# A change to a kernel

A Trainium2 kernel in raw Bass. Each change is traced through the code before it is run; then its result is given, and at the end why.

## The inputs

From the reference program:

~~~python
D_MODEL = 2048
BATCH = 1
SEQ = 512
DEPTH = 1
CHUNK = 64
N_MEM = 256
RMS_EPS = 1e-5
NEG_INF = -1e30
A_HEAD_DIM = 64
A_WIDTH = D_MODEL // 4
A_HEADS = A_WIDTH // A_HEAD_DIM
A_PREV_CHUNKS = 8
A_MAX_REL = 128
B_HEAD_DIM = 64
B_WIDTH = D_MODEL // 2
B_HEADS = B_WIDTH // B_HEAD_DIM
B_LORA_W = 64
B_LORA_A = 64
B_LORA_V = 32
B_LORA_G = 160
B_GN_EPS = 64e-5
C_HEAD_DIM = 64
C_WIDTH = D_MODEL // 4
C_HEADS = C_WIDTH // C_HEAD_DIM
C_KV_HEADS = 2
C_KV_WIDTH = C_KV_HEADS * C_HEAD_DIM
C_WINDOW = 128
C_PREV_CHUNKS = C_WINDOW // CHUNK - 1
T5_BUCKETS = 32
T5_MAX_DIST = 128
MIX_WIDTH = A_WIDTH + B_WIDTH + C_WIDTH
X_HEADS = 4
X_HEAD_DIM = 128
X_WIDTH = X_HEADS * X_HEAD_DIM
D_FF = 4 * D_MODEL
B_SHIFT_SIZES = (B_WIDTH, B_WIDTH, B_WIDTH, B_LORA_W, B_LORA_A, B_LORA_G)
B_SHIFT_WIDTH = sum(B_SHIFT_SIZES)
B_SHIFT_SPLITS = [int(i) for i in np.cumsum(B_SHIFT_SIZES)[:-1]]
B_OFF = 3 * A_WIDTH
C_OFF = B_OFF + B_SHIFT_WIDTH
~~~

The reference program's inputs, by name, type and shape:

~~~text
x: float32 [1, 512, 2048]
mem: float32 [1, 256, 2048]
norm_mix: float32 [1, 2048]
w_in: float32 [1, 2048, 5664]
w_vres_down: float32 [0, 2048, 32]
w_out: float32 [1, 2048, 2048]
a_rel_bias: float32 [1, 257, 8]
rwkv_mu: float32 [1, 3360]
rwkv_mu_vres: float32 [0, 32]
rwkv_w0: float32 [1, 1024]
rwkv_w_up: float32 [1, 64, 1024]
rwkv_a0: float32 [1, 1024]
rwkv_a_up: float32 [1, 64, 1024]
rwkv_v0: float32 [0, 1024]
rwkv_v_up: float32 [0, 32, 1024]
rwkv_g_up: float32 [1, 160, 1024]
rwkv_k_k: float32 [1, 1024]
rwkv_k_a: float32 [1, 1024]
rwkv_r_k: float32 [1, 16, 64]
rwkv_ln_w: float32 [1, 1024]
rwkv_ln_b: float32 [1, 1024]
c_sinks: float32 [1, 8]
t5_bias: float32 [32, 8]
norm_x: float32 [1, 2048]
norm_mem: float32 [1, 2048]
x_wq: float32 [1, 2048, 512]
x_wk: float32 [1, 2048, 512]
x_wv: float32 [1, 2048, 512]
x_wo: float32 [1, 512, 2048]
norm_mlp: float32 [1, 2048]
mlp_w1: float32 [1, 2048, 8192]
mlp_w2: float32 [1, 8192, 2048]
norm_final: float32 [2048]
~~~

## The kernel

This version passes the check below. Parts that the changes do not touch are left out, as marked.

~~~python
from contextlib import ExitStack
import numpy as np
import concourse.bass as bass
from concourse import mybir
F32 = mybir.dt.float32
F32R = mybir.dt.float32r
ALU = mybir.AluOpType
ACT = mybir.ActivationFunctionType
P = 128
SEQ, D, N_MEM, D_FF = 512, 2048, 256, 8192
TT = SEQ // P
KT = D // P
L = 64
NC = SEQ // L
PAIRS = 8
A_TILES = 12
C_TILES = 6
QKV = A_TILES + C_TILES
UNITS = 8
RAW = 4
LORA_W, PAIR_W, REST_W = 288, 384, 512
SPL_IN, SPL = 3, 2
SPLIT_W = max(SPL_IN * 2 * PAIR_W, SPL * 2 * REST_W)
G_C = 1
G_PAIR = G_C + C_TILES // 3
G_A = G_PAIR + PAIRS
G_IN = G_A + A_TILES // 3
# ... lines 28 to 41 left out
MU_R, MU_K, MU_V, W0, A0, K_K, K_A, R_K, N_PRM = range(9)
HALF_W0, HALF_A0, ONE_MINUS_KA = range(3)
LEVELS = [2, 4, 8, 16]
B = 32
def hybrid_layer(nc, x, x_turned, mem_turned, gains, w_lora, w_pairs, w_rest, w_down, pair_prm, fin_prm, gup_tail, lora_mu,
                 a_line, c_line, sinks, norm_final, out):
    top = ExitStack()
    with top:
        def alloc(stack):
            return lambda name, shape, dt=F32: stack.enter_context(nc.sbuf_tensor(name, shape, dt))
# ... lines 52 to 57 left out
        w_hi = sb("w_hi", [P, SPLIT_W], F32R)
        w_lo = sb("w_lo", [P, SPLIT_W], F32R)
# ... lines 60 to 67 left out
        scr_y = nc.dram_tensor("scr_y", (PAIRS, P, SEQ), F32).ap()
        scr_qkv = nc.dram_tensor("scr_qkv", (QKV // 3, 3, P, SEQ), F32).ap()
        lay1, lay2, lay3 = ExitStack(), ExitStack(), ExitStack()
        s1 = alloc(lay1)
        x_t = s1("x_t", [P, KT, SEQ])
        x_sq = s1("x_sq", [P, 4, SEQ])
        x_sum = s1("x_sum", [P, SEQ])
        lay1.close()
        s2 = alloc(lay2)
        rr, kk_, vv = s2("r_s", [P, SEQ]), s2("k_s", [P, SEQ]), s2("v_s", [P, SEQ])
# ... lines 78 to 89 stand in the diff
        g_pad = s2("g_pad", [P, NC, L + 1])
        g_last = s2("g_last", [P, 2, NC])
        z_s, u_s = s2("z_s", [P, L]), s2("u_s", [P, L])
        st_s, st_g = s2("state", [P, 2, L]), s2("state_decayed", [P, L])
        prm, prm2 = s2("prm", [P, N_PRM + P]), s2("prm2", [P, 3])
        fprm, gup2 = s2("fprm", [P, 2 + P]), s2("gup2", [P, P])
# ... lines 96 to 102 stand in the diff
        s2("gap_b", [P, 5 * L])
        pad = [s2(f"pad{i}", [P, 1 + SEQ]) for i in range(3)]
        bonus_v = s2("bonus_v", [P, 3, SEQ])
        cen2 = s2("cen2", [P, L])
        bonv = [bonus_v[:, i, :] for i in range(3)]
        m128 = bonus_v[:, :, :].rearrange("p a b -> p (a b)")[:, 0:10 * P].rearrange("p (i n) -> p i n", n=P)
        lay2.close()
        s3 = alloc(lay3)
        h = s3("h", [P, TT, D])
        m_tmp = ExitStack()
        s5 = alloc(m_tmp)
# ... lines 114 to 141 left out
        x_tmp.close()
        s6 = alloc(lay3)
        xq_t = s6("xq_t", [P, 4, SEQ])
        xv_tok = s6("xv_tok", [P, 2, 512])
        x_zero = s6("x_zero", [P, N_MEM])
        x_s, x_p, x_pT = s6("x_s", [P, 2, N_MEM]), s6("x_p", [P, 4, N_MEM]), s6("x_pT", [P, 2, N_MEM])
        x_c = s6("x_c", [P, 4, 4])
        relu_t = s6("relu_t", [P, 2, SEQ])
        inv_row = diag[:, :, :].rearrange("p a b -> p (a b)")
        lay3.close()
        s = {n: sem(n) for n in """
# ... lines 153 to 163 stand in the diff
            f_done r_done raw_done s_ready mh_done ml_done
            t_ready op_hi op_split op_used op_evac squares_done last_done last_root
            out_ready out_scaled out_stored
            """.split()}
        xt_in = [sem(f"xt_in{u}") for u in range(UNITS)]
        w_landed = [sem(f"w_landed{i}") for i in range(RAW)]
        b_landed = [sem(f"b_landed{i}") for i in range(4)]
        def part(c):
            return slice(c * L, (c + 1) * L)
        HALF = (slice(0, L), slice(L, P))
# ... lines 174 to 182 left out
        def bank(b):
            return ps[:, b, :]
# ... lines 185 to 192 left out
        def col(buf, i):
            return buf[:, i:i + 1]
# ... lines 195 to 199 left out
        def rest_slot(buf, u):
            return buf[:, u % SPL * 2 * REST_W:(u % SPL + 1) * 2 * REST_W]
# ... lines 202 to 240 left out
            return buf[:, slot, :, :].rearrange("p k n -> p (k n)")
        def att_steps(v):
            if v < 4:
                return []
# ... lines 245 to 251 stand in the diff
            return (0, P) if i == 0 else (P * (i - 1), 2 * P)
        def unit_of(n):
            t, i = n // 4, n % 4
            return (("A", t, i) + a_window(i)) if t < 4 else (("C", t, i) + c_window(i))
# ... lines 256 to 339 left out
        def _(pool):
            steps = [0]
            def step(ins):
                steps[0] += 1
                ins.then_inc(s["pool_step"], 1)
                pool.wait_ge(s["pool_step"], steps[0])
# ... lines 346 to 351 left out
            pool.dma_start(prm[:, :], pair_prm[0]).then_inc(s["prm_in"], 16)
# ... lines 353 to 368 left out
            for i, b in enumerate(LEVELS):
                level(m128[:, 3 + i, :], b)
            for dst, src in ((mk_up, 0), (mk_upi, 1)):
                for hf in HALF:
                    step(nc.gpsimd.tensor_copy(dst[hf, :], m128[hf, src, hf]))
            for k in range(4):
                rows = block_rows(k)
                step(nc.gpsimd.tensor_copy(eye_b[rows, :], ident[rows, rows]))
                step(nc.gpsimd.tensor_copy(mk_1[rows, :], m128[rows, 2, rows]))
                for i in range(len(LEVELS)):
                    step(nc.gpsimd.tensor_copy(mk_lev[rows, i, :], m128[rows, 3 + i, rows]))
# ... lines 380 to 390 stand in the diff
                step(nc.gpsimd.memset(pad[i][:, 0:1], 0.0))
            step(nc.gpsimd.memset(g_pad[:, :, 0:1], 1.0))
            pool.sem_inc(s["consts"], 1)
            for g in range(G_C, G_IN):
                (q, elem), _, (f, fin) = stages(g)
# ... lines 396 to 401 stand in the diff
                    pool.wait_ge(s["fprm_in"], 32 * (f + 1))
                    step(nc.gpsimd.tensor_scalar(yc[:, :], yc[:, :], col(fprm, 0), col(fprm, 1), ALU.mult, ALU.add))
                    step(nc.gpsimd.tensor_tensor(yc[:, :], yc[:, :], bonv[f % 3][:, :], ALU.add))
                    pool.wait_ge(s["gate_ev"], f + 1)
                    nc.gpsimd.tensor_tensor(yc[:, :], yc[:, :], gs[:, :], ALU.mult).then_inc(s["y_fin"], 1)
                    pool.wait_ge(s["y_fin"], f + 1)
                    pool.dma_start(scr_y[f], yc[:, :]).then_inc(s["y_stored"], 16)
                    if f < PAIRS - 1:
# ... lines 410 to 418 stand in the diff
                b, _ = qkv_block(g)
                if b is not None and g < G_IN - 1:
                    pool.wait_ge(s["in_evac"], 3 * (g + 1))
                    for m in range(3):
                        pool.dma_start(scr_qkv[b, m], pad[m][:, 1:1 + SEQ]).then_inc(s["qkv_stored"], 16)
            pool.dma_start(sink[:, :], sinks.to_broadcast([P, 8])).then_inc(s["sink_in"], 16)
            for t in range(8):
# ... lines 426 to 430 left out
                for half in range(2):
# ... lines 432 to 452 left out
                    if n == 7:
                        pool.wait_ge(s["y_lo"], PAIRS)
# ... lines 455 to 465 left out
        def _(act):
            def copy(dst, src, scale=1.0):
                return nc.scalar.activation(dst, src, ACT.Copy, scale=scale)
            def hi(slot, landed, dst, used):
                act.wait_ge(w_landed[slot], 16 * landed)
                if used is not None:
                    act.wait_ge(s["w_used"], used)
                copy(dst, w_raw[:, slot, 0:dst.shape[-1]]).then_inc(s["w_hi_done"], 1)
# ... lines 474 to 479 left out
            def square_sum(t, j, src, junk):
                nc.scalar.activation(junk, src, ACT.Square, accum_out=ssq[:, t, j:j + 1])
                act.drain()
# ... lines 483 to 486 left out
            def load_tables(func):
                nc.scalar.activation(tiny[:, :], ident[:, 0:1], func)
                act.drain()
# ... lines 490 to 494 left out
            def gained_hi(kt, gidx, dst, src):
                copy(dst[:, kt, :], src[:, kt, :], scale=gain[:, gidx, kt:kt + 1]).then_inc(s["norm_hi"], 1)
# ... lines 497 to 500 left out
            def squared(j, kt, dst, src):
                if kt >= 4:
                    act.wait_ge(s["sum_ready"], KT * j + kt - 3)
                nc.scalar.activation(dst[:, kt % 4, :], src[:, kt, :], ACT.Square).then_inc(s["sq_ready"], 1)
# ... lines 505 to 507 left out
            def turned_hi(k, nb, gidx, tile):
                for kt in range(4 * nb, 4 * nb + 4):
                    act.wait_ge(s["tr_mm"], KT * (k - 2) + kt + 1)
                    copy(tile(kt), bank(turn_bank(k, kt)), scale=gain[:, gidx, kt:kt + 1]).then_inc(s["norm_hi"], 1)
# ... lines 512 to 519 left out
                x_hi(n)
                hi_in(n)
            mem_hi = mid_hi[:, :, :].rearrange("p a (b n) -> p (a b) n", n=N_MEM)
            def position(p, g):
                (q, elem), _, (f, fin) = stages(g)
# ... lines 525 to 530 stand in the diff
                if p == 0 and elem:
                    act.wait_ge(s["small_prm"], q + 1)
                    act.wait_ge(s["zw_mm"], q + 1)
                    nc.scalar.activation(sg[:, :], bank(4), ACT.Tanh, scale=0.5,
                                         bias=col(prm2, HALF_W0)).then_inc(s["zw_ev"], 1)
                    act.wait_ge(s["za_mm"], q + 1)
                    nc.scalar.activation(aa[:, :], bank(5), ACT.Tanh, scale=0.5,
# ... lines 538 to 549 stand in the diff
                    copy(v_tok[par][:, :], bank(3)).then_inc(s["vtok_ev"], 1)
                if p == 4 and elem:
                    act.wait_ge(s["cum_ready"], q + 1)
                    nc.scalar.activation(g_pad[:, :, 1:1 + L], chunks(cs), ACT.Exp, scale=-LOGW).then_inc(s["g_ready"], 1)
                    nc.scalar.activation(g_inv[:, :], cs[:, :], ACT.Exp, scale=LOGW).then_inc(s["g_ready"], 1)
                if p == 5 and fin:
                    act.wait_ge(s["gate_mm"], f + 1)
                    copy(gs[:, :], bank(5)).then_inc(s["gate_ev"], 1)
                if p == 6 and elem:
                    act.wait_ge(s["ss_max"], q + 1)
                    nc.scalar.activation(pad[1][:, 1:1 + SEQ], pad[1][:, 1:1 + SEQ], ACT.Sqrt).then_inc(s["ss_sqrt"], 1)
                if p == 7 and fin:
                    act.wait_ge(s["var_eps"], f + 1)
                    nc.scalar.activation(ysq[:, :], ysq[:, :], ACT.Sqrt).then_inc(s["var_sqrt"], 1)
                if p == 7 and elem:
                    load_tables(ACT.Exp)
                if p == 9 and elem:
                    act.wait_ge(s["ktok_mm"], q + 1)
                    copy(k_tok[par][:, :], bank(3)).then_inc(s["ktok_ev"], 1)
                if p == 13 and elem:
                    act.wait_ge(s["btok_mm"], q + 1)
                    copy(b_tok[par][:, :], bank(3)).then_inc(s["btok_ev"], 1)
                if p in (14, 16, 18, 20) and elem:
                    lv = (p - 14) // 2
                    act.wait_ge(s["xT_mm"], V_PER_PAIR * q + lv + 1)
                    copy(inv_b[:, :], ps[:, 5, NC * B:]).then_inc(s["xT_ev"], 1)
            for g in range(G_IN):
                _, (c, chain), (f, fin) = stages(g)
                if fin:
                    act.wait_ge(s["y_mm"], f + 1)
                    if f:
                        act.wait_ge(s["y_stored"], 16 * f)
                    copy(yc[:, :], bank(7)).then_inc(s["y_ev"], 1)
                for u in range(UNITS):
# ... lines 584 to 593 left out
                    if g == 1 and u == 0:
                        act.wait_ge(s["lora_shift"], 1)
                        nc.scalar.activation(lora[0:L, 0, :], lora[0:L, 0, :], ACT.Tanh).then_inc(s["lora_act"], 1)
                        nc.scalar.activation(lora[:, 1:3, :], lora[:, 1:3, :], ACT.Tanh, scale=0.5).then_inc(s["lora_act"], 1)
                    if chain:
                        act.wait_ge(s["z_mm"], NC * c + u + 1)
                        copy(z_s[:, :], ps[:, 6, 0:L]).then_inc(s["z_ev"], 1)
                    position(3 * u, g)
                    if chain:
                        act.wait_ge(s["u_mm"], NC * c + u + 1)
# ... lines 604 to 610 stand in the diff
                if n:
                    act.wait_ge(s["o_mm"], n)
                copy(att_pT[:, half, 0:keys], ps[:, 6, 0:keys]).then_inc(s["pT_ev"], 1)
            def att_exp(n, half):
                kind, t, i, key0, keys = unit_of(n)
# ... lines 616 to 622 left out
            def att_step(st):
# ... lines 624 to 629 left out
                if n >= 0 and n % 4 == 3:
                    t = n // 4
                    act.wait_ge(s["o_mm"], n + 1)
                    copy(act_hi[:, t if t < 4 else t + 8, :], bank(7)).then_inc(s["o_hi"], 1)
            act.wait_ge(s["sink_in"], 16)
            for g in range(G_XK, G_XQ):
                for u in range(UNITS):
# ... lines 637 to 643 left out
                    if 4 <= v < 4 + PAIRS:
                        act.wait_ge(s["y_landed"], 16 * PAIRS)
# ... lines 646 to 666 left out
            for st in range(16 + 3):
                n = st
                if n < 16:
# ... lines 670 to 672 left out
                    nc.scalar.activation(x_p[:, n % 4, :], x_s[:, n % 2, :], ACT.Exp, bias=x_c[:, n % 4, 1:2],
                                         scale=rq[:, 0, n % 4:n % 4 + 1],
# ... lines 675 to 770 left out
        def _(dve):
            V = nc.vector
            def lo(n, slot, dst, high):
                dve.wait_ge(s["w_hi_done"], n + 1)
                V.tensor_tensor(dst, w_raw[:, slot, 0:dst.shape[-1]], high.bitcast(F32),
                                ALU.subtract).then_inc(s["w_split"], 1)
# ... lines 777 to 807 left out
            def gained_lo(k, kt, gidx, dst_hi, dst_lo, src):
                dve.wait_ge(s["norm_hi"], KT * k + kt + 1)
                V.scalar_tensor_tensor(dst_lo[:, kt, :], src[:, kt, :], gain[:, gidx, kt:kt + 1],
                                       dst_hi[:, kt, :].bitcast(F32), ALU.mult, ALU.subtract).then_inc(s["norm_lo"], 1)
# ... lines 812 to 815 left out
            def turned_lo(k, nb, gidx, tile_hi, tile_lo):
                for kt in range(4 * nb, 4 * nb + 4):
                    dve.wait_ge(s["norm_hi"], KT * k + kt + 1)
                    V.scalar_tensor_tensor(tile_lo(kt), bank(turn_bank(k, kt)), gain[:, gidx, kt:kt + 1],
                                           tile_hi(kt).bitcast(F32), ALU.mult, ALU.subtract).then_inc(s["norm_lo"], 1)
# ... lines 821 to 829 left out
            T1, T2 = pad[0][:, 1:1 + SEQ], pad[1][:, 1:1 + SEQ]
            ka_col, rk_col, kk_col = col(prm, K_A), col(prm, R_K), col(prm, K_K)
            def masked(dst, b, m):
                return V.tensor_tensor(chunks(dst), ps[:, b, :].rearrange("p (c t) -> p c t", c=NC),
                                       over_chunks(m), ALU.mult)
            mem_hi = mid_hi[:, :, :].rearrange("p a (b n) -> p (a b) n", n=N_MEM)
            mem_lo = mid_lo[:, :, :].rearrange("p a (b n) -> p (a b) n", n=N_MEM)
            def position(p, g):
                (q, elem), _, (f, fin) = stages(g)
# ... lines 839 to 844 stand in the diff
                if p == 0 and elem:
                    dve.wait_ge(s["prm_in"], 16 * (q + 1))
                    V.tensor_scalar(prm2[:, 0:2], prm[:, W0:W0 + 2], 0.5, None, ALU.mult)
                    V.tensor_scalar(prm2[:, 2:3], ka_col, -1.0, 1.0, ALU.mult, ALU.add).then_inc(s["small_prm"], 1)
                    dve.wait_ge(s["in_evac"], 3 * (q + G_PAIR + 1))
                    for dst, src in zip((rr, kk_, vv), pad):
                        V.tensor_tensor(dst[:, :], src[:, 0:SEQ], src[:, 1:1 + SEQ], ALU.subtract)
                if p == 1 and elem:
                    dve.drain()
                    for i, (dst, src) in enumerate(zip((rr, kk_, vv), pad)):
                        last = V.scalar_tensor_tensor(dst[:, :], dst[:, :], col(prm, MU_R + i), src[:, 1:1 + SEQ],
                                                      ALU.mult, ALU.add)
                    last.then_inc(s["shifted"], 1)
                if p == 2 and elem:
                    dve.wait_ge(s["zw_ev"], q + 1)
                    V.tensor_scalar(sg[:, :], sg[:, :], 0.5, 0.5, ALU.mult, ALU.add)
                    dve.wait_ge(s["za_ev"], q + 1)
                    V.tensor_scalar(aa[:, :], aa[:, :], 0.5, 0.5, ALU.mult, ALU.add)
                if p == 3 and elem:
# ... lines 864 to 869 stand in the diff
                if p == 5 and fin:
                    dve.wait_ge(s["var_mm"], f + 1)
                    V.tensor_scalar(ysq[:, :], bank(3), GN_EPS, None, ALU.add).then_inc(s["var_eps"], 1)
                if p == 5 and elem:
                    dve.drain()
# ... lines 875 to 886 stand in the diff
                if p == 8 and elem:
                    V.reciprocal(T2[:, SEQ // 2:], T2[:, SEQ // 2:])
                    dve.drain()
                    V.scalar_tensor_tensor(kkn[:, :], kk_[:, :], kk_col, T2, ALU.mult, ALU.mult)
                if p == 8 and elem:
                    dve.drain()
                    V.scalar_tensor_tensor(chunks(aT[par]), chunks(kkn), -1.0, g_pad[:, :, 0:L],
                                           ALU.mult, ALU.mult).then_inc(s["ab_ready"], 1)
                if p == 9 and elem:
                    V.tensor_tensor(aa[:, :], aa[:, :], kkn[:, :], ALU.mult)
                if p == 10 and elem:
                    dve.drain()
                    V.tensor_tensor(aa[:, :], aa[:, :], g_inv[:, :], ALU.mult).then_inc(s["bt_ready"], 1)
                if p == 10 and elem:
                    dve.wait_ge(s["bon_mm"], q + 1)
                    if q >= 3:
                        dve.wait_ge(s["y_fin"], q - 2)
                    V.tensor_tensor(bonv[q % 3][:, :], bank(5), vv[:, :], ALU.mult).then_inc(s["bon_ev"], 1)
                if p == 11 and elem:
                    dve.wait_ge(s["mak_mm"], q + 1)
                    masked(makT[par], 4, mk_up[:, :]).then_inc(s["mak_ev"], 1)
                    dve.wait_ge(s["mrk_mm"], q + 1)
                    masked(mrkT[par], 5, mk_upi[:, :]).then_inc(s["mrk_ev"], 1)
# ... lines 910 to 916 stand in the diff
                    dve.drain()
                    V.tensor_tensor(packed_chunks(inv[:, :]), packed_chunks(inv[:, :]), over_chunks(eye_b[:, :]),
                                    ALU.add).then_inc(s["inv_init"], 1)
                if p == 13 and fin:
                    dve.wait_ge(s["var_sqrt"], f + 1)
                    V.reciprocal(ysq[:, :], ysq[:, :]).then_inc(s["rstd_ready"], 1)
                if p >= 14 and p % 2 == 0 and elem:
                    lv = (p - 14) // 2
                    dve.wait_ge(s["t_mm"], T_PER_PAIR * q + lv + 1)
                    if lv < len(LEVELS):
                        V.tensor_tensor(packed_chunks(t_lev[:, :]), packed_chunks(ps[:, 4, 0:NC * B]),
                                        over_chunks(mk_lev[:, lv, :]), ALU.mult).then_inc(s["t_ev"], 1)
                    else:
                        V.tensor_copy(t_lev[:, :], ps[:, 4, 0:NC * B]).then_inc(s["t_ev"], 1)
                        dve.wait_ge(s["xT_mm"], V_PER_PAIR * q + lv + 1)
                        masked(invT[par], 3, mk_upi[:, :]).then_inc(s["xT_ev"], 1)
                    if lv == 0:
                        dve.wait_ge(s["mrb_mm"], q + 1)
                        masked(mrbT[par], 3, mk_upi[:, :]).then_inc(s["mrb_ev"], 1)
                if p >= 15 and p % 2 == 1 and elem:
                    lv = (p - 15) // 2
                    if lv < len(LEVELS):
                        dve.wait_ge(s["x_mm"], X_PER_PAIR * q + lv + 1)
                        V.tensor_tensor(inv[:, :], inv[:, :], ps[:, 5, 0:NC * B], ALU.add).then_inc(s["x_ev"], 1)
# ... lines 941 to 946 left out
            def evacuate(g, m):
# ... lines 948 to 951 left out
                if m == 0:
# ... lines 953 to 958 left out
                    else:
                        dve.wait_ge(s["bon_ev"], g - G_PAIR)
# ... lines 961 to 964 left out
            for g in range(G_IN):
                _, (c, chain), _ = stages(g)
                for u in range(UNITS):
# ... lines 968 to 978 left out
                    if g == 1 and u == 0:
# ... lines 980 to 986 left out
                        dve.drain()
# ... lines 988 to 995 left out
                    if chain and u:
                        dve.drain()
                        V.tensor_scalar(st_g[:, :], st_s[:, u % 2, :], g_last[:, c % 2, u:u + 1], None, ALU.mult)
                    for third in range(3):
                        if chain and third == 2 and u < NC - 1:
                            dve.wait_ge(s["s_mm"], (NC - 1) * c + u + 1)
                            dst, gl = st_s[:, (u + 1) % 2, :], g_last[:, c % 2, u:u + 1]
                            if u == 0:
                                V.tensor_scalar(dst, ps[:, 6, 2 * L:3 * L], gl, None, ALU.mult).then_inc(s["s_ev"], 1)
                            else:
                                dve.drain()
# ... lines 1007 to 1015 stand in the diff
                if kind == "C":
                    V.tensor_tensor(att_c[:, j, 2:3], att_c[:, j, 2:3], att_c[:, j, 3:4], ALU.add)
                    dve.drain()
                V.reciprocal(att_c[:, j, 0:1], att_c[:, j, 2:3])
                dve.drain()
# ... lines 1021 to 1046 left out
            def att_out_lo(st):
                n = st - 1
                if n >= 0 and n % 4 == 3:
# ... lines 1050 to 1052 left out
                    V.tensor_tensor(act_lo[:, mt, :], bank(7), act_hi[:, mt, :].bitcast(F32),
                                    ALU.subtract).then_inc(s["o_lo"], 1)
# ... lines 1055 to 1113 left out
            for st in range(16 + 3):
                n = st
                if n < 16:
# ... lines 1117 to 1119 left out
                    V.tensor_tensor_reduce(out=x_s[:, n % 2, :], in0=ps[:, n % 2, 0:N_MEM], in1=x_zero[:, :],
                                           scale=1.0, scalar=-3e38, op0=ALU.add, op1=ALU.max,
# ... lines 1122 to 1143 left out
            def up_lo(c, u):
                lo(UNITS * (G_MLP + c) + u, u % RAW, rest_slot(w_lo, u), rest_slot(w_hi, u))
# ... lines 1146 to 1176 left out
            def op_add(c, n):
# ... lines 1178 to 1181 left out
                for t in range(2):
                    dst = h[:, 2 * i + t, cols]
                    V.tensor_tensor(dst, dst, bank(2 * SET_OF[n] + t), ALU.add).then_inc(s["op_evac"], 1)
# ... lines 1185 to 1192 left out
            def sum_low(c, a, high, sums_read):
                dve.wait_ge(s["mh_done"], 7 * c + high)
# ... lines 1195 to 1198 left out
                V.tensor_tensor(quarter(*low_of(a)), quarter(sums, a), quarter(sum_hi, a).bitcast(F32),
                                ALU.subtract).then_inc(s["ml_done"], 1)
            def mlp_body(c, last=False):
                op_lo(c - 1, 0)
                sum_low(c - 1, A11, 1, 0)
                token_sums(c - 1)
# ... lines 1205 to 1222 stand in the diff
                            last_weight_sum(c - 1, 1)
                    if pair == 5:
                        rectified(c, 0)
                        rectified(c, 1)
                    up_lo(c + (pair + 4) // UNITS, (pair + 4) % UNITS)
# ... lines 1228 to 1236 left out
            for u in range(UNITS):
# ... lines 1238 to 1245 left out
                if u == 5:
                    dve.wait_ge(s["row_mm"], 3)
                    V.tensor_copy(inv_row, bank(0)).then_inc(s["op_evac"], 2)
# ... lines 1249 to 1289 left out
        def _(pe):
            mm = nc.tensor.matmul
# ... lines 1292 to 1317 left out
            def diagonal_grams(b, lhsT, rhs):
                for c in range(NC):
                    for k in (0, 2, 1, 3):
                        hf, cols = HALF[k // 2], block_cols(c, k)
                        last = mm(ps[block_rows(k), b, packed(c)], lhsT[hf, cols], rhs[hf, cols], start=True, stop=True)
                return last
# ... lines 1324 to 1343 left out
            def corner_t(b):
                for c in range(NC):
                    for k in (0, 2):
                        last = mm(ps[block_rows(k + 1), b, packed(c)], m_abT[block_rows(k), block_cols(c, k + 1)],
                                  inv[block_rows(k), packed(c)], start=True, stop=True)
                return last
            def corner_x(b, whole):
                for c in range(NC):
                    for k in (0, 2):
                        rows, cols = block_rows(k + 1), block_cols(c, k + 1)
# ... lines 1354 to 1360 stand in the diff
                if g == 0 and p == 21:
                    row_of_sums(0, x_sum[:, :], 3, SEQ)
                if p == 0 and elem:
                    pe.wait_ge(s["prm_in"], 16 * (q + 1))
# ... lines 1365 to 1368 left out
                    mm(bank(4), prm[0:L, N_PRM:], lora[0:L, 0, :], start=True, stop=True).then_inc(s["zw_mm"], 1)
                    mm(bank(5), prm[L:P, N_PRM:], lora[L:P, 0, :], start=True, stop=True).then_inc(s["za_mm"], 1)
                if p == 3 and elem:
                    pe.wait_ge(s["shifted"], q + 1)
                    if q:
# ... lines 1374 to 1390 stand in the diff
                if p == 8 and elem:
                    pe.wait_ge(s["bon_in"], q + 1)
# ... lines 1393 to 1399 stand in the diff
                    if fin:
                        pe.wait_ge(s["var_eps"], f + 1)
                    to_tokens(3, kk_dec).then_inc(s["ktok_mm"], 1)
                if p == 10 and elem:
                    pe.wait_ge(s["ab_ready"], q + 1)
                    pe.wait_ge(s["ss_max"], q + 1)
                    grams(4, kk_dec, aT[par]).then_inc(s["mak_mm"], 1)
                if p == 11 and elem:
                    pe.wait_ge(s["bon_ev"], q + 1)
                    grams(5, kk_dec, rT[par]).then_inc(s["mrk_mm"], 1)
# ... lines 1410 to 1416 stand in the diff
                    pe.wait_ge(s["ktok_ev"], q + 1)
                    to_tokens(3, aa).then_inc(s["btok_mm"], 1)
                if p >= 14 and p % 2 == 0 and elem:
                    lv = (p - 14) // 2
                    if lv == 0:
                        pe.wait_ge(s["btok_ev"], q + 1)
                        grams(3, aa, rT[par]).then_inc(s["mrb_mm"], 1)
                        pe.wait_ge(s["inv_init"], q + 1)
# ... lines 1425 to 1430 left out
                    else:
                        corner_t(4).then_inc(s["t_mm"], 1)
                        pe.wait_ge(s["mrb_ev"], q + 1)
                        inv_turned(lambda c, k: ps[block_rows(k), 3, block_cols(c, k)]).then_inc(s["xT_mm"], 1)
                if p >= 15 and p % 2 == 1 and elem:
# ... lines 1436 to 1440 left out
                    else:
                        corner_x(3, invT[par]).then_inc(s["xT_mm"], 1)
            def chain_z(c, u):
                par = c % 2
                dst = ps[:, 6, 0:L]
                if u:
                    pe.wait_ge(s["s_ev"], (NC - 1) * c + u)
# ... lines 1448 to 1450 left out
                last.then_inc(s["z_mm"], 1)
            def chain_u(c, u):
                par = c % 2
                if u == 0:
                    pe.wait_ge(s["xT_ev"], V_PER_PAIR * (c + 1))
                pe.wait_ge(s["z_ev"], NC * c + u + 1)
                both(ps[:, 6, L:2 * L], invT[par][:, part(u)], z_s, True, True).then_inc(s["u_mm"], 1)
            def chain_sy(c, u):
                par = c % 2
# ... lines 1460 to 1698 left out
            def down_op(c, n):
# ... lines 1700 to 1704 left out
                low, slot = low_of(a)
# ... lines 1706 to 1721 left out
            def whole_product(u, t, k):
                kt, i, tp = 2 * (u % 2) + k, t // 2, slice(t % 2 * P, (t % 2 + 1) * P)
                a = kt // 2 + 2 * i
                low, slot = low_of(a)
# ... lines 1726 to 1757 left out
def kernel(x, mem, norm_mix, w_in, w_vres_down, w_out, a_rel_bias, rwkv_mu, rwkv_mu_vres, rwkv_w0, rwkv_w_up, rwkv_a0,
# ... lines 1759 to 1800 left out
    prm = np.stack([v.reshape(PAIRS, P) for v in vecs], axis=2)
    wa_up = np.concatenate([arr(rwkv_w_up)[0], arr(rwkv_a_up)[0]], axis=0).reshape(P, PAIRS, P).transpose(1, 0, 2)
    g_up = arr(rwkv_g_up)[0].reshape(160, PAIRS, P).transpose(1, 0, 2)
    fin = np.stack([arr(rwkv_ln_w)[0].reshape(PAIRS, P), arr(rwkv_ln_b)[0].reshape(PAIRS, P)], axis=2)
# ... lines 1805 to 1827 left out
~~~

## The check

Each version is built for the chip and then run in the instruction-level simulator with its race detector on. The run must end, and the outputs must be finite and agree with the reference within bounds. A version can fail by a data race, a semaphore race, a deadlock, NaN or inf, wrong values, a read of memory that it has not written, or a refusal by the build. The simulator fills memory that was never written with NaN and refuses most reads of bytes that still belong to an earlier tile.

## Change 1, to the kernel above

~~~diff
--- before.py
+++ after.py
@@ -78,12 +78,18 @@
         sg, aa, cs = s2("sig_w", [P, SEQ]), s2("a_gate", [P, SEQ]), s2("cum_sig", [P, SEQ])
         g_inv = s2("g_inv", [P, SEQ])
         kkn, kp, kk_dec = s2("kk_norm", [P, SEQ]), s2("k_mod", [P, SEQ]), s2("k_dec", [P, SEQ])
+        var_tmp = ExitStack()
+        y2_hi, y2_lo = (alloc(var_tmp)(n, [P, SEQ], F32R) for n in ("y_sq_hi", "y_sq_lo"))
+        var_tmp.close()
         m_abT = s2("m_abT", [P, SEQ])
         inv, inv_b, t_lev = (s2(n, [P, NC * B]) for n in ("inv", "inv_turned", "t_level"))
-        s2("gap_a", [P, 3 * NC * B])
-        spare, yc, ysq, gs = s2("spare", [P, SEQ]), s2("y_cent", [P, SEQ]), s2("y_sq", [P, SEQ]), s2("gate", [P, SEQ])
+        sq_hi, sq_lo = s2("sq_hi", [P, SEQ], F32R), s2("sq_lo", [P, SEQ], F32R)
+        s2("gap_a", [P, NC * B])
+        r_first, ysq, gs = s2("r_dec0", [P, SEQ]), s2("y_sq", [P, SEQ]), s2("gate", [P, SEQ])
         two = lambda name: [s2(f"{name}{i}", [P, SEQ]) for i in range(2)]
-        rT, aT, b_tok, k_tok, v_tok = two("r_dec"), two("a_dec"), two("b_tok"), two("k_tok"), two("v_tok")
+        yc, r_second = s2("y_cent", [P, SEQ]), s2("r_dec1", [P, SEQ])
+        rT = [r_first, r_second]
+        aT, b_tok, k_tok, v_tok = two("a_dec"), two("b_tok"), two("k_tok"), two("v_tok")
         makT, mrbT = two("makT"), two("mrbT")
         rms_row, ones = s2("rms_row", [P, SEQ]), s2("ones", [P, P])
         mrkT, invT = two("mrkT"), two("invT")
@@ -96,7 +102,7 @@
         lora = s2("lora", [P, 3, SEQ])
         lmu = s2("lora_mu", [P, 3])
         rm = s2("restart", [P, SEQ])
-        eye2, ones2, mean2 = s2("eye2", [P, L]), s2("ones2", [P, P]), s2("mean2", [P, P])
+        eye2, ones2, mean2 = s2("eye2", [P, L]), s2("ones2", [P, P], F32R), s2("mean2", [P, P], F32R)
         mk_up, mk_upi = s2("mk_up", [P, L]), s2("mk_upi", [P, L])
         mk_1, eye_b = s2("mk_1", [P, B]), s2("eye_b", [P, B])
         mk_lev = s2("mk_lev", [P, len(LEVELS), B])
@@ -153,11 +159,11 @@
             rq_ready sq_ready sum_ready row_mm row_mean row_root row_ready in_done memt_in gain_in prm_in fprm_in lmu_in consts ones_set zeroed pool_step
             ssq_act ms_ready rms_sqrt tr_mm norm_hi norm_lo
             w_hi_done w_split w_used in_evac lora_shift lora_act
-            small_prm shifted zw_mm za_mm zw_ev za_ev sq_k ss_mm ss_max ss_sqrt cum_ready g_ready bon_in bon_mm bon_ev
+            small_prm shifted zw_mm za_mm zw_ev za_ev sq_k sq_split ss_mm ss_max ss_sqrt cum_ready g_ready bon_in bon_mm bon_ev
             vtok_mm vtok_ev ktok_mm ktok_ev btok_mm btok_ev ab_ready kt_ready bt_ready
-            mak_mm mak_ev mrk_mm mrk_ev mrb_mm mrb_ev mab_mm mabT_mm inv_init
+            mak_mm mak_ev mrk_mm mrk_ev mrb_mm mrb_ev mabT_mm inv_init
             t_mm t_ev x_mm x_ev xT_mm xT_ev
-            z_mm z_ev u_mm u_ev s_mm s_ev y_mm y_ev ysq_ready var_mm var_eps var_sqrt rstd_ready gate_mm gate_ev y_fin y_stored
+            z_mm z_ev u_mm u_ev s_mm s_ev y_mm y_ev ysq_ready var_split var_mm var_eps var_sqrt rstd_ready gate_mm gate_ev y_fin y_stored
             qkv_stored v_in y_landed y_hi y_lo vt_mm vt_ev qk_in bias_in bias_ready sink_in
             sc_mm sc_max sc_neg p_exp p_ready seam pT_mm pT_ev o_mm o_hi o_lo
             h_in gout_in bank_evac xs_mm xs_max xs_neg xp_exp xp_ready xpT_mm xpT_ev xo_mm xo_hi xo_lo xvt_mm xvt_ev
@@ -245,7 +251,7 @@
             steps_ = [v - 4] if v < 23 else [2 * v - 27, 2 * v - 26] if v < 28 else [v + 1]
             return [st for st in steps_ if st <= ATT_PAIRS]
         def mem_tiles(p, g):
-            return range(2 * (p - 13), 2 * (p - 12)) if g == G_IN - 1 and 13 <= p < 21 else ()
+            return range(2 * (p - 9), 2 * (p - 8)) if g == G_IN - 1 and 9 <= p < 17 else ()
         def a_window(i):
             return 0, P * (i + 1)
         def c_window(i):
@@ -380,11 +386,11 @@
             for hf in HALF:
                 step(nc.gpsimd.tensor_copy(eye2[hf, :], ident[hf, hf]))
             step(nc.gpsimd.tensor_scalar(cen2[:, :], eye2[:, :], -1.0 / L, None, ALU.add))
-            step(nc.gpsimd.memset(ones2[:, :], 0.0))
-            step(nc.gpsimd.memset(mean2[:, :], 0.0))
-            for hf in HALF:
-                step(nc.gpsimd.memset(ones2[hf, hf], 1.0))
-                step(nc.gpsimd.memset(mean2[hf, hf], 1.0 / L))
+            for i, dst, value in ((7, ones2, 1.0), (8, mean2, 1.0 / L)):
+                step(nc.gpsimd.memset(m128[:, i, :], 0.0))
+                for hf in HALF:
+                    step(nc.gpsimd.memset(m128[hf, i, hf], value))
+                step(nc.gpsimd.tensor_copy(dst[:, :], m128[:, i, :]))
             step(nc.gpsimd.memset(rm[:, :], 1.0))
             step(nc.gpsimd.memset(chunks(rm)[:, :, 0:1], 0.0))
             for i in range(3):
@@ -396,6 +402,10 @@
                 if elem and q < PAIRS - 1:
                     pool.wait_ge(s["bon_ev"], q + 1)
                     pool.dma_start(prm[:, :], pair_prm[q + 1]).then_inc(s["prm_in"], 16)
+                if g == G_IN - 2:
+                    pool.wait_ge(s["y_mm"], PAIRS)
+                    pool.dma_start(h[:, 2:4, :].rearrange("p t (u n) -> p (t u) n", n=2 * N_MEM),
+                                   mem_turned.rearrange("u p n -> p u n")).then_inc(s["memt_in"], 16)
                 if fin:
                     pool.wait_ge(s["rstd_ready"], f + 1)
                     step(nc.gpsimd.tensor_tensor(yc[:, :], yc[:, :], ysq[:, :], ALU.mult))
@@ -410,9 +420,6 @@
                         pool.dma_start(fprm[:, :], fin_prm[f + 1]).then_inc(s["fprm_in"], 16)
                         pool.dma_start(gup2[96:P, :], gup_tail[f + 1]).then_inc(s["fprm_in"], 16)
                 if g == G_IN - 1:
-                    pool.wait_ge(s["y_stored"], 16 * PAIRS)
-                    pool.dma_start(h[:, 2:4, :].rearrange("p t (u n) -> p (t u) n", n=2 * N_MEM),
-                                   mem_turned.rearrange("u p n -> p u n")).then_inc(s["memt_in"], 16)
                     pool.wait_ge(s["qkv_stored"], 48 * (QKV // 3 - 1))
                     for i, t in enumerate((8, A_TILES + 5)):
                         pool.dma_start(att_pT[:, i, :], scr_qkv[t // 3, t % 3]).then_inc(s["v_in"], 16)
@@ -525,6 +532,7 @@
                 par = q % 2
                 if g == G_IN - 1 and p == 8:
                     act.wait_ge(s["memt_in"], 16)
+                    act.wait_ge(s["y_stored"], 16 * PAIRS)
                 for kt in mem_tiles(p, g):
                     squared(1, kt, mem_sq, mem_t)
                     gained_hi(kt, 2, mem_hi, mem_t)
@@ -538,12 +546,14 @@
                                          bias=col(prm2, HALF_A0)).then_inc(s["za_ev"], 1)
                 if p == 2 and elem:
                     act.wait_ge(s["shifted"], q + 1)
+                    nc.scalar.activation(sq_hi[:, :], kk_[:, :], ACT.Square, scale=col(prm, K_K))
                     nc.scalar.activation(pad[0][:, 1:1 + SEQ], kk_[:, :], ACT.Square,
                                          scale=col(prm, K_K)).then_inc(s["sq_k"], 1)
                 if p == 3 and fin:
                     if f:
                         act.wait_ge(s["y_fin"], f)
                     act.wait_ge(s["y_ev"], f + 1)
+                    nc.scalar.activation(y2_hi[:, :], yc[:, :], ACT.Square)
                     nc.scalar.activation(ysq[:, :], yc[:, :], ACT.Square).then_inc(s["ysq_ready"], 1)
                 if p == 3 and elem:
                     act.wait_ge(s["vtok_mm"], q + 1)
@@ -604,7 +614,7 @@
                         copy(u_s[:, :], ps[:, 6, L:2 * L]).then_inc(s["u_ev"], 1)
                     position(3 * u + 1, g)
                     position(3 * u + 2, g)
-            hi(0, UNITS * G_IN // RAW + 1, rest_slot(w_hi, 0), UNITS * G_IN)
+            hi(0, UNITS * G_IN // RAW + 1, rest_slot(w_hi, 0), UNITS * G_IN - 1)
             def att_turned(n, half):
                 keys = unit_of(n)[4]
                 act.wait_ge(s["pT_mm"], 2 * n + half + 1)
@@ -839,6 +849,7 @@
                 par = q % 2
                 if g == G_IN - 1 and p == 8:
                     dve.wait_ge(s["memt_in"], 16)
+                    dve.wait_ge(s["y_stored"], 16 * PAIRS)
                 for kt in mem_tiles(p, g):
                     summed(1, kt, mem_sum, mem_sq)
                     gained_lo(1, kt, 2, mem_hi, mem_lo, mem_t)
@@ -864,6 +875,12 @@
                     dve.drain()
                     V.tensor_tensor_scan(cs[:, :], rm[:, :], sg[:, :], 0.0, ALU.mult, ALU.add).then_inc(s["cum_ready"], 1)
                     V.tensor_scalar(kp[:, :], aa[:, :], ka_col, prm2[:, 2:3], ALU.mult, ALU.add)
+                    dve.wait_ge(s["sq_k"], q + 1)
+                    V.tensor_tensor(sq_lo[:, :], T1, sq_hi[:, :].bitcast(F32), ALU.subtract).then_inc(s["sq_split"], 1)
+                if p == 4 and fin:
+                    dve.wait_ge(s["ysq_ready"], f + 1)
+                    V.tensor_tensor(y2_lo[:, :], ysq[:, :], y2_hi[:, :].bitcast(F32),
+                                    ALU.subtract).then_inc(s["var_split"], 1)
                 if p == 5 and elem:
                     dve.wait_ge(s["ss_mm"], q + 1)
                     V.tensor_scalar(T2, bank(4), 1e-24, None, ALU.max).then_inc(s["ss_max"], 1)
@@ -875,12 +892,15 @@
                     V.tensor_tensor(kp[:, :], kp[:, :], kk_[:, :], ALU.mult)
                 if p == 6 and elem:
                     dve.drain()
-                    V.scalar_tensor_tensor(T1, rr[:, :], rk_col, kp[:, :], ALU.mult, ALU.mult).then_inc(s["bon_in"], 1)
+                    V.scalar_tensor_tensor(sq_hi[:, :], rr[:, :], rk_col, kp[:, :], ALU.mult, ALU.mult)
+                    V.scalar_tensor_tensor(T1, rr[:, :], rk_col, kp[:, :], ALU.mult, ALU.mult)
                 if p == 6 and elem:
                     dve.wait_ge(s["g_ready"], 2 * (q + 1))
                     V.tensor_tensor(kk_dec[:, :], kp[:, :], g_inv[:, :], ALU.mult).then_inc(s["kt_ready"], 1)
                     V.tensor_tensor(chunks(rT[par]), chunks(rr), g_pad[:, :, 1:1 + L], ALU.mult)
                     V.tensor_copy(g_last[:, par, :], g_pad[:, :, L:L + 1].rearrange("p c o -> p (c o)"))
+                    dve.drain()
+                    V.tensor_tensor(sq_lo[:, :], T1, sq_hi[:, :].bitcast(F32), ALU.subtract).then_inc(s["bon_in"], 1)
                 if p == 7 and elem:
                     dve.wait_ge(s["ss_sqrt"], q + 1)
                     V.reciprocal(T2[:, 0:SEQ // 2], T2[:, 0:SEQ // 2])
@@ -910,7 +930,6 @@
                 if p == 12 and elem:
                     dve.wait_ge(s["mabT_mm"], q + 1)
                     masked(m_abT, 5, mk_up[:, :])
-                    dve.wait_ge(s["mab_mm"], q + 1)
                     V.tensor_tensor(packed_chunks(inv[:, :]), packed_chunks(ps[:, 4, 0:NC * B]), over_chunks(mk_1[:, :]),
                                     ALU.mult)
                 if p == 13 and elem:
@@ -1007,9 +1026,10 @@
                                 V.scalar_tensor_tensor(dst, ps[:, 6, 2 * L:3 * L], gl, st_g[:, :],
                                                        ALU.mult, ALU.add).then_inc(s["s_ev"], 1)
                         position(3 * u + third, g)
+                        if g == G_IN - 1 and u == UNITS - 1 and third == 0:
+                            lo(UNITS * G_IN, 0, rest_slot(w_lo, 0), rest_slot(w_hi, 0))
                         if g and u == UNITS - 1:
                             evacuate(g, third)
-            lo(UNITS * G_IN, 0, rest_slot(w_lo, 0), rest_slot(w_hi, 0))
             def att_divide(n, half):
                 kind, keys, j = unit_of(n)[0], unit_of(n)[4], slot_of(n, half)
                 dve.wait_ge(s["p_exp"], 2 * n + half + 1)
@@ -1205,18 +1225,19 @@
                 op_lo(c - 1, 1)
                 first_weight_sums(c - 1, 0)
                 sum_low(c - 1, A12, 2, 4)
+                up_lo(c, 2)
                 sum_low(c - 1, S2, 4, 4)
                 sum_low(c - 1, S1, 5, 2)
                 last_weight_sum(c - 1, 0)
                 sum_low(c - 1, A21, 6, 3)
                 sum_low(c - 1, S4, 7, 4)
                 sum_low(c - 1, A22, 3, 1)
-                up_lo(c, 2)
-                up_lo(c, 3)
                 for pair in range(6):
                     for n in (2 * pair, 2 * pair + 1):
                         op_add(c - 1, n)
                         op_lo(c - 1, n + 2)
+                        if n == 1:
+                            up_lo(c, 3)
                         if n == 5:
                             first_weight_sums(c - 1, 1)
                         if n == 6:
@@ -1354,7 +1375,9 @@
                         last = mm(ps[block_rows(k), b, cols], t_lev[rows, packed(c)], whole[rows, cols],
                                   start=True, stop=True)
                 return last
-            T1 = pad[0][:, 1:1 + SEQ]
+            def sums_of_split(b, weights, high, low):
+                mm(bank(b), weights[:, :], high[:, :], start=True, stop=False)
+                return mm(bank(b), weights[:, :], low[:, :], start=False, stop=True)
             def position(p, g):
                 (q, elem), _, (f, fin) = stages(g)
                 par = q % 2
@@ -1374,17 +1397,17 @@
                         pe.wait_ge(s["xT_ev"], V_PER_PAIR * q)
                     to_tokens(3, vv, cen2).then_inc(s["vtok_mm"], 1)
                 if p == 4 and elem:
-                    pe.wait_ge(s["sq_k"], q + 1)
+                    pe.wait_ge(s["sq_split"], q + 1)
                     pe.wait_ge(s["zw_ev"], q + 1)
-                    mm(bank(4), ones2[:, :], T1, start=True, stop=True).then_inc(s["ss_mm"], 1)
+                    sums_of_split(4, ones2, sq_hi, sq_lo).then_inc(s["ss_mm"], 1)
                 if p == 5 and fin:
-                    pe.wait_ge(s["ysq_ready"], f + 1)
+                    pe.wait_ge(s["var_split"], f + 1)
                     if elem:
                         pe.wait_ge(s["vtok_ev"], q + 1)
                         pe.wait_ge(s["za_ev"], q + 1)
                     else:
                         pe.wait_ge(s["xT_ev"], V_PER_PAIR * PAIRS)
-                    mm(bank(3), mean2[:, :], ysq[:, :], start=True, stop=True).then_inc(s["var_mm"], 1)
+                    sums_of_split(3, mean2, y2_hi, y2_lo).then_inc(s["var_mm"], 1)
                     pe.wait_ge(s["fprm_in"], 32 * (f + 1))
                     mm(bank(5), fprm[:, 2:2 + P], lora[:, 1, :], start=True, stop=False)
                     mm(bank(5), gup2[96:P, :], lora[96:P, 2, :], start=False, stop=True).then_inc(s["gate_mm"], 1)
@@ -1393,7 +1416,7 @@
                     if fin:
                         pe.wait_ge(s["gate_ev"], f + 1)
                     pe.wait_ge(s["za_ev"], q + 1)
-                    mm(bank(5), ones2[:, :], T1, start=True, stop=True).then_inc(s["bon_mm"], 1)
+                    sums_of_split(5, ones2, sq_hi, sq_lo).then_inc(s["bon_mm"], 1)
                 if p == 9 and elem:
                     pe.wait_ge(s["kt_ready"], q + 1)
                     pe.wait_ge(s["vtok_ev"], q + 1)
@@ -1410,7 +1433,7 @@
                 if p == 12 and elem:
                     pe.wait_ge(s["bt_ready"], q + 1)
                     pe.wait_ge(s["mak_ev"], q + 1)
-                    diagonal_grams(4, aT[par], aa).then_inc(s["mab_mm"], 1)
+                    diagonal_grams(4, aT[par], aa)
                     pe.wait_ge(s["mrk_ev"], q + 1)
                     grams(5, aa, aT[par]).then_inc(s["mabT_mm"], 1)
                 if p == 13 and elem:
~~~

### Trace

1. The diff, hunk by hunk.
 - Layout: adds `y2_hi`, `y2_lo` in `var_tmp`, closed before `m_abT`; adds `sq_hi`, `sq_lo`; shrinks `gap_a`; drops `spare`; moves `yc` and splits the place of `rT`.
 - `ones2`, `mean2` become F32R.
 - Semaphores: `sq_split`, `var_split` added, `mab_mm` removed.
 - `mem_tiles`: positions 13..20 become 9..16.
 - Pool constants: built in `m128` slots 7 and 8, then copied.
 - Pool: the `mem_turned` DMA into `h[:, 2:4, :]` moves from `G_IN - 1` to `G_IN - 2`, before `fin`, waiting on `y_mm`.
 - ACT: a `y_stored` wait at p 8; extra Squares into `sq_hi`, `y2_hi`; the `hi` threshold falls by one.
 - DVE: a `y_stored` wait; `sq_lo`, `y2_lo` subtractions; `bon_in` moves; the `mab_mm` wait goes; `lo(UNITS * G_IN, ...)` moves earlier; two `up_lo` calls move.
 - PE: `sums_of_split` on banks 4, 3 and 5; the `mab_mm` increment goes.

2. Layout in slots of 512 fp32 (2 KiB per partition), counted from the base of `lay2`. `rr, kk_, vv` are 0..2, `sg, aa, cs` 3..5, `g_inv` 6, `kkn, kp, kk_dec` 7..9. Then `y2_hi` is 10 and `y2_lo` is 11. After `var_tmp.close()`, `m_abT` is 10, `inv` and `inv_b` together are 11, and `t_lev` is the first half of 12. `sq_hi` is 12.5..13.5, `sq_lo` 13.5..14.5, `gap_a` 14.5..15, `r_first` 15, `ysq` 16, `gs` 17, `yc` 18, `r_second` 19. The old order gave `yc` 15, `ysq` 16, `gs` 17 and `rT` 18, 19. Both end at 20, so the total does not grow.

3. Do `y2_hi` and `y2_lo` collide with `m_abT` and `inv` of the previous pair? The last `m_abT` read is `corner_t(4)` at p 22, and DVE waits for its `t_mm`. DVE then gives `shifted` at p 1 of the next group, for which ACT waits at p 2, before the p 3 Square into `y2_hi`. In the group with chain 7 and no `elem`, ACT waits for `z_mm` of the new chain instead, issued by PE after p 23; the TensorE page states that matmuls complete in program order. In the other direction, DVE waits for `var_mm` at p 5 before writing `m_abT` at p 12. This pair of uses is ordered.

4. `sq_hi`, `sq_lo`. ACT writes `sq_hi`, then `pad[0]` with `sq_k`; DVE waits for `sq_k`, writes `sq_lo` and gives `sq_split`, for which PE waits. DVE overwrites `sq_hi` at p 6 after `dve.wait_ge(s["ss_mm"], q + 1)` at p 5. The p 6 subtraction follows a `dve.drain()`. The next pair's Square follows `shifted`, and DVE waited for `bon_mm` at p 10. Closed.

5. Constants. `LEVELS` use `m128` slots 3..6, so 7 and 8 are free of ten, and `bonus_v` holds 1536 against 1280 elements. Each step waits on `pool_step`, and `tensor_copy` writes the F32R tiles. Both operands of the new matmuls are F32R. Closed.

6. Removed `mab_mm`. PE issues `diagonal_grams(4, ...)` before `grams(5, ...)` with `mabT_mm`. Matmuls complete in order, so `mabT_mm` covers bank 4 as well. Closed.

7. The moved memory DMA. Which bytes? `h` is `[P, 4, 2048]` and is the first allocation of `lay3`, directly after `lay2.close()`, so it starts at the same base. `h[:, 2:4, :]` is elements 4096..8191, slots 8..15. It covers `kp`, `kk_dec`, `m_abT`, `inv`, `inv_b`, `t_lev`, `sq_hi`, `sq_lo`, `r_first`, and also `y2_hi` (10) and `y2_lo` (11). `yc` has gone out to 18; under the old layout slot 15 explains the old `y_stored` wait.

8. Which work runs in group `G_IN - 2`? `G_C` = 1, `G_PAIR` = 3, `G_A` = 11, `G_IN` = 15, so this is g = 13. `stages` is left out, but the waits fix it. At p 0 of `elem`, DVE waits for `in_evac` at `3 * (q + G_PAIR + 1)`, evacuations that DVE itself makes at the end of group q + 3, so `elem` q runs no earlier than g = q + 4. `evacuate` waits for `bon_ev` at `g - G_PAIR`, which is q + 1 for q = g - 4. So pairs run at 4..11. Chain c needs `xT_ev` of all levels, ending at p 22 and 23, hence g = c + 5, 5..12. ACT waits for `y_mm` at f + 1 at the head of the `fin` group, before its chain copies, hence g = f + 6, 6..13. The last `fin`, f = 7, is in g = 13.

9. Is that `fin` ordered with the DMA? In g = 13, Pool waits only for `y_mm` ≥ 8, satisfied at the end of chain 7, and issues the DMA ahead of its own `fin` work. ACT waits for the same `y_mm`, copies `yc`, and at p 3 runs `nc.scalar.activation(y2_hi[:, :], yc[:, :], ACT.Square)` after `y_fin` ≥ 7 and `y_ev` ≥ 8. DVE writes `y2_lo` at p 4 after `ysq_ready` ≥ 8. PE reads both at p 5 after `var_split` ≥ 8.

10. None of these waits names `memt_in`. Its printed waits are `act.wait_ge(s["memt_in"], 16)` and the DVE twin, both at `G_IN - 1`, p 8, a group later. In the other direction the DMA does not wait for `ysq_ready`, `var_split` or `var_mm`. The DMA writes slots 10 and 11 while ACT and DVE write them and PE reads them, with nothing ordering any of it. The DMA page leaves a full completion semaphore as the ordering available.

11. Would the other occupants of slots 8..15 be safe? `kp`, `kk_dec`, `sq_hi`, `sq_lo` belong to pairs that ended at g = 11, and rT of chain 7 is `r_second`, with `y_mm` 8 behind it. Only the two new split tiles are live, and they are the ones laid under `m_abT` and `inv`.

12. `mem_tiles`: p 9..16 gives kt 0..15, all after p 8. Both engines also wait for `y_stored` 128 there, given by g = 13. No cycle, because Pool issues that store before g = 14.

13. The `hi` threshold: 119 uses have finished units 0..118. Unit 119 uses split slot 119 % 3 = 2, columns 1536..2303, while `rest_slot(w_hi, 0)` is 0..1023. Disjoint. The moved `lo` waits for `w_hi_done` 121; ACT's remaining printed positions at p 21..23 of g = 14 wait on nothing DVE does later. Lines 584 to 593 are left out, so the rest of that unit is not judged. The moved `up_lo` calls rest on left-out lines as well.

14. Weighing. The fault of steps 7 to 10 exists on every schedule, since no semaphore links the two sides. The memory rows or the last variance could be overwritten, but the unordered accesses come first. The forecast is a data race between the early `mem_turned` DMA and the last pair's `y2_hi` and `y2_lo`.

Verdict before the run: it fails with a data race (chance of passing: 5 in 100).

### Result

The version failed with a data race.

~~~text
RaceCondition: Single-core race (core 0)
WRITE(y_sq_hi) without proper synchronization with prior op WRITE(h) that updates memt_in to 16, but this WRITE only waited on memt_in >= 0. The prior op is SDMA packets on SWDGE queue 0 (qPoolDynamic) engines 0,1,2,3,4,5,6,7,8,9,10,11,12,13,14,15 (#44 on engine 0).
Prior Instruction I-1788 :  PL DMACopy wait:S[y_mm]>=8 out=[dt.float32@h_set+4096:[[8192, 128], [512, 8], [1, 512]]] in=[dt.float32@in_mem_turned_set:[[512, 128], [65536, 8], [1, 512]]] queue=qPoolDynamic mode=Copy oob_is_err=True cce_op=AluOpType.bypass single_packet=False ant_dge_precooked=False  update:S[memt_in]+=16
Current Instruction I-2927 : ACT Activation wait:S[y_ev]>=8 out=[dt.float32r@y_sq_hi_set:[[512, 128], [1, 512]]] in=[dt.float32@y_cent_set:[[512, 128], [1, 512]], 0, 1, 0] func=ActivationFunctionType.Square 
~~~

## Trying a fix

Steps 7 to 10 found this: I-1788, the `mem_turned` DMA, waits only for `y_mm` ≥ 8, and I-2927, the last `y2_hi` Square, sees `memt_in` ≥ 0. A repair must hold the DMA until `var_mm` 8, the final read of both split tiles.

~~~diff
--- before.py
+++ after.py
@@ -405,4 +405,5 @@
                 if g == G_IN - 2:
                     pool.wait_ge(s["y_mm"], PAIRS)
+                    pool.wait_ge(s["var_mm"], PAIRS)
                     pool.dma_start(h[:, 2:4, :].rearrange("p t (u n) -> p (t u) n", n=2 * N_MEM),
                                    mem_turned.rearrange("u p n -> p u n")).then_inc(s["memt_in"], 16)
~~~

`var_mm` 8 follows `var_split` 8, hence the last writes of `y2_hi` and `y2_lo` and both matmul reads. No cycle appears: that product needs only `y_fin` 7 and earlier work from Pool, while Pool's `rstd_ready` wait comes later. The early DMA stays in `G_IN - 2`. The remaining risk is a second fault in the moved `mem_tiles`, `lo` or `up_lo`, whose left-out neighbours cannot be traced; it weighs less than the closed race. Chance of passing: 83 in 100.

The patched version passed the check.

The run confirms that waiting for `var_mm` 8 orders the DMA after both split tiles; the patched version was not run on a chip. The patch cures the fault and keeps the DMA in `G_IN - 2`, but gives up its overlap with the last pair's variance work up to p 5. "A repair must hold the DMA" is too strong: split tiles placed outside slots 8 to 15 would do too. The `y_mm` wait is now redundant.

## Why change 1 failed

The deciding rule comes from the Trainium skill's DMA page: a dependent access is ordered by waiting on a semaphore, and a DMA's data has landed only at the full completion count. The same holds in reverse: the engine that issues a DMA has to wait for another engine's last use of the bytes it fills. Before the change, `y_stored` at `16 * PAIRS` gave that order.

A chip could give wrong values too: memory rows could overwrite the variance split, or the split the rows.

The trace in hindsight. Step 7 with steps 8 to 10 decided it. Step 8 inferred the group numbers from waits because `stages` is left out; the message agrees with f = 7, but does not print the group. Step 13 rested partly on left-out lines. The patched version keeps the removal of `mab_mm`, the lowered `hi` threshold, the moved `lo` and the moved `up_lo` calls, so the passing run bears them out together in the simulator, though none was tested alone. The overwritten values of step 14 were not seen, since the checker stopped first.

To carry over. When a DMA into a later layout is moved earlier, compute its byte range against every tile still in use in that group, including new temporaries laid under tiles whose own use has ended. Each overlap with a tile that another engine still uses needs the DMA to wait for the tile's last use, or one of the two to lie elsewhere; a wait on the DMA's completion before the tile is written helps only if the loaded data is no longer needed.
